# A change to a kernel

A Trainium2 kernel in raw Bass. Each change is traced through the code before it is run; then its result is given, and at the end why.

## The inputs

From the reference program:

~~~python
D_MODEL = 1024
BATCH = 1
SEQ = 512
DEPTH = 1
DEC_BATCH = 1
DEC_SEQ = 32
PAST_LEN = 512
CHUNK = 64
CONV_W = 4
EPS = 1e-6
DN_HEADS = 8
DN_DK = 128
DN_DV = 128
DN_QK = DN_HEADS * DN_DK
DN_V = DN_HEADS * DN_DV
DN_CONV_CH = 2 * DN_QK + DN_V
LRU_WIDTH = D_MODEL
LRU_BLOCKS = 8
LRU_BDIM = LRU_WIDTH // LRU_BLOCKS
LRU_C = 8.0
PEER_HEADS = 8
PEER_NKEYS = 128
PEER_N = PEER_NKEYS * PEER_NKEYS
PEER_DK = 128
PEER_DKH = PEER_DK // 2
PEER_TOPK = 16
PEER_TOKEN_BLOCK = 128
IN_SPLITS = (DN_CONV_CH, DN_V, LRU_WIDTH, LRU_WIDTH, D_MODEL, D_MODEL, DN_HEADS, DN_HEADS)
IN_COLS = DN_CONV_CH + DN_V + 2 * LRU_WIDTH + 2 * D_MODEL + 2 * DN_HEADS
kernel_name = "hybrid_gdn_rglru_peer_stream_step"
~~~

The reference program's inputs, by name, type and shape:

~~~text
x_prompt: float32 [1, 512, 1024]
x_sample: float32 [1, 32, 1024]
state_dn: float32 [1, 1, 8, 128, 128]
state_dn_conv: float32 [1, 1, 3, 3072]
state_lru_h: float32 [1, 1, 1024]
state_lru_conv: float32 [1, 1, 3, 1024]
w_in: float32 [1, 1024, 8208]
dn_conv_w: float32 [1, 4, 3072]
dn_a_log: float32 [1, 8]
dn_dt_bias: float32 [1, 8]
dn_norm_g: float32 [1, 128]
lru_conv_w: float32 [1, 4, 1024]
lru_conv_b: float32 [1, 1024]
lru_w_r: float32 [1, 8, 128, 128]
lru_b_r: float32 [1, 8, 128]
lru_w_i: float32 [1, 8, 128, 128]
lru_b_i: float32 [1, 8, 128]
lru_lambda: float32 [1, 1024]
w_branch_a: float32 [1, 1024, 1024]
w_branch_b: float32 [1, 1024, 1024]
w_out: float32 [1, 1024, 1024]
ln1_g: float32 [1, 1024]
ln2_g: float32 [1, 1024]
peer_w_q: float32 [1, 1024, 1024]
peer_keys: float32 [1, 8, 2, 128, 64]
peer_u: float32 [1, 16384, 1024]
peer_v: float32 [1, 16384, 1024]
final_g: float32 [1024]
~~~

## The kernel

This version passes the check below. Parts that the changes do not touch are left out, as marked.

~~~python
from contextlib import ExitStack
import concourse.bass as bass
import numpy as np
from concourse import mybir
F32 = mybir.dt.float32
I32 = mybir.dt.int32
U32 = mybir.dt.uint32
ALU = mybir.AluOpType
ACT = mybir.ActivationFunctionType
AX_X = mybir.AxisListType.X
ds = bass.ds
P = 128
D = 1024
KC = D // P
TP, TS = 512, 32
NT = TP + TS
HALF = NT // 2
NTILE = TP // P
H = 8
CW = 4
HIST = CW - 1
N1 = 2 * P
N2 = NT - N1
# ... lines 24 to 30 left out
LEVELS = 7
RING = 4
SLOTS = 8
# ... lines 34 to 40 stand in the diff
    with ctx:
        def sb(name, shape, dt=F32):
            return ctx.enter_context(nc.sbuf_tensor(name, shape, dt))
        def sem(name):
            return ctx.enter_context(nc.semaphore(name))
# ... lines 46 to 51 left out
        ln1 = sb("ln1", [P, KC])
# ... lines 53 to 64 left out
        w_ba = sb("w_ba", [P, KC, 2 * H])
# ... lines 66 to 78 left out
        lru_h1 = sb("lru_h1", [P, KC])
        RINGS = 8704
        TD = RINGS + 7 * 2 * D
        STATE = 34816
        TAIL = 39168
        WHI = TAIL + RING * KC * P
        W1 = KC * N1
        arena = sb("arena", [P, 47520])
        def view(at, *dims):
            n = int(np.prod(dims))
            v = arena[:, at:at + n]
            if len(dims) == 1:
                return v
            if len(dims) == 2:
                return v.rearrange("p (a b) -> p a b", b=dims[1])
            return v.rearrange("p (a b c) -> p a b c", b=dims[1], c=dims[2])
# ... lines 95 to 101 stand in the diff
        gelu_y = view(STATE - 4 * D, KC, N1)
        wr_v, wi_v = view(STATE - 2 * D, KC, P), view(STATE - D, KC, P)
        wring = [view(TAIL + s * KC * P, KC, P) for s in range(RING)]
        o1 = WHI + 2 * KC * P
        xpad = [view(o1 + s * 260, 260) for s in range(2)]
# ... lines 107 to 114 stand in the diff
        rmat, umat, qk = ct, pmat, dec
        o_sb, o_sq = nmat, pmat
        rqk = sb("rqk", [P, 2, H])
        ro = sb("ro", [P, H])
        state = {True: view(STATE, H, P), False: sb("state_s", [P, H, P])}
        x2 = view(STATE + D, D)
        n2 = [view(STATE + 2 * D, D), view(STATE - 2 * D, D)]
        gf = view(STATE - D, D)
        fin = view(STATE + 3 * D, D)
        assert STATE + 4 * D + 2 * P <= TAIL
        ring = [view(RINGS + s * 2 * D, 2 * D) for s in range(7)] + [view(STATE - 4 * D, 2 * D)]
        td = [view(T0, 6 * KC, P), view(TD, 6 * KC, P), view(TD, 6 * KC, P), view(TD, 6 * KC, P + TS)]
        assert TD + 6 * KC * (P + TS) <= STATE - 4 * D
        x2s = view(TD + 4 * KC * (P + TS), D)
        n2s = view(TD + 5 * KC * (P + TS), D)
        NB = KC * (P + TS)
        mix_b, n2t_b, q_b = ([view(j * NB, KC, n) for n in (P, P, P, P + TS)] for j in range(3))
        W2 = KC * N2
        NG = view(0, KC, NP2)
        LC, LA = view(KC * NP2, KC, N2), view(KC * NP2 + W2, KC, N2)
        o3 = KC * NP2 + 2 * W2
        VB = view(o3, KC // 2, N2)
        yc = [view(o3 + s * NP2, NP2) for s in range(2)]
        sg = [view(o3 + s * N2, N2) for s in range(2)]
        gy = [view(o3 + (2 + s) * N2, N2) for s in range(2)]
        stg = [view(o3 + 4 * N2 + s * (P + TS), P + TS) for s in range(3)]
        assert o3 + 4 * N2 + 3 * (P + TS) <= RINGS
# ... lines 142 to 171 left out
        ps = ctx.enter_context(nc.psum_tensor("ps", [P, 8, 512], F32))
# ... lines 173 to 175 left out
        chunk_in = [sem(f"chunk_in{s}") for s in range(RING)]
# ... lines 177 to 182 left out
        prod_ready = sem("prod_ready")
        prod_used = sem("prod_used")
# ... lines 185 to 192 left out
        lru_root = sem("lru_root")
        lru_step = sem("lru_step")
        lru_done = sem("lru_done")
        lru_ob_n = sem("lru_ob_n")
# ... lines 197 to 241 left out
        d_og = sem("d_og")
        d_rel = sem("d_rel")
# ... lines 244 to 249 stand in the diff
        ng_zero = sem("ng_zero")
        g_gate_mm = sem("g_gate_mm")
# ... lines 252 to 306 left out
        PARAMS = [(ident, "ident"), (upper, "upper"), (lvl, "lvl"), (fold, "fold"),
                  (iota16, "iota16"), (dn_w, "dn_conv_w"), (lru_w, "lru_conv_w"),
                  (lru_b, "lru_conv_b"), (b_r, "lru_b_r"), (b_i, "lru_b_i"), (lam, "lru_lambda"),
                  (h0, "state_lru_h"), (dn_hist, "state_dn_conv"), (lru_hist, "state_lru_conv"),
                  (dn_g, "dn_norm_g"), (w_ba, "w_ba")]
# ... lines 312 to 320 stand in the diff
        PICK_AT = (1, 4, 7)
        LAG = 1
# ... lines 323 to 325 left out
        PICKS = 19
# ... lines 327 to 331 left out
        def uses(k):
            return k * 16
# ... lines 334 to 346 left out
        def chain(eng, sem_, base, constant=None):
            n = [0]
            def link(ins):
                n[0] += 1
                ins.then_inc(sem_, 1)
                if constant is not None:
                    wait_apart(eng, sem_, base + n[0], constant)
                else:
                    eng.wait_ge(sem_, base + n[0])
            return link, n
# ... lines 357 to 373 left out
        def used_after(c):
            return sum(src not in ("g2", "gate") for src, _, _ in feed[:c + 1])
# ... lines 376 to 379 left out
        def landed(c):
            return uses(N_STREAM // RING + c // RING + 1)
# ... lines 382 to 398 left out
        def picks_at(kk, part):
            for n in range(LAG, NPICK):
                first = 12 * (n - LAG) if n < H else TOPK * (n - LAG)
# ... lines 402 to 407 stand in the diff
            return ps[0:L, 2 + 3 * g + j, :].rearrange("p (h i) -> p h i", h=HG)
        PA, PB, PC = range(3)
# ... lines 410 to 416 left out
        for u in range(NTILE):
            if u == 2:
                BG = stages
                stages += 87
                feed += [("stream", CH_LX + n, BG + n) for n in range(KC)]
                feed += [("gate", j, BG + 17) for j in range(2)]
                for first, at in ((CH_GA, 18), (CH_Z, 26), (CH_LY, 34)):
                    feed += [("stream", first + n, BG + at + n) for n in range(KC)]
                for n in range(KC):
                    feed += [("stream", CH_GB + n, BG + 44 + 2 * n), ("stream", CH_BB + n, BG + 45 + 2 * n)]
                feed += [("stream", CH_QKV + m, BG + 60 + m) for m in range(3 * KC)]
# ... lines 428 to 444 left out
        class Weave:
# ... lines 446 to 448 left out
            def to(self, stage):
                while self.at < stage:
                    for p in self.parts:
                        while p[0] == self.at:
                            p[0] = next(p[1], stages)
                            assert p[0] >= self.at
                    self.at += 1
        def trunk(delta, tail, second):
            parts = list(second)
            for u in range(NTILE):
                for t in (u, NTILE) if u == 3 else (u,):
                    parts += [delta(t, g, BD[t] + g) for g in range(2)]
                parts.append(tail(u, BT[u]))
            return Weave(parts)
# ... lines 463 to 467 left out
        def _(sp):
            for c in range(KC):
                sp.dma_start(x_t[:, c, :], a["x_t"][:, c, :]).then_inc(x_in[c], 16)
            sp.dma_start(ln1[:], a["ln1_g"]).then_inc(ln_in, 16)
            for s in range(RING):
                sp.dma_start(wring[s], a["stream"][s]).then_inc(chunk_in[s], 16)
# ... lines 474 to 477 left out
            for dst, name in ((alog, "dn_a_log"), (dtb, "dn_dt_bias")):
                sp.dma_start(dst[:], a[name].broadcast_to([P, H])).then_inc(params_in, 16)
# ... lines 480 to 490 stand in the diff
                        yield 0
                        sp.wait_ge(prod_ready, PR_BA)
# ... lines 493 to 501 left out
                    src, i, _ = feed[c]
                    w = wslot[c % RING]
                    if src == "stream":
                        sp.dma_start(w, a["stream"][i].rearrange("p k n -> p (k n)")).then_inc(chunk_in[c % RING], 16)
                    elif src == "gate":
                        sp.dma_start(w, (a["lru_w_r"], a["lru_w_i"])[i].rearrange("p k n -> p (k n)")
                                     ).then_inc(chunk_in[c % RING], 16)
                    elif src == "w_a":
                        sp.dma_start(w, a["w_a"][i].rearrange("p k n -> p (k n)")).then_inc(chunk_in[c % RING], 16)
                    elif src == "w_out":
                        sp.dma_start(w, a["w_out"][:, i, :]).then_inc(chunk_in[c % RING], 16)
                    elif src == "g2":
                        sp.dma_start(w, a["ln2_g"].broadcast_to([P, D])).then_inc(chunk_in[c % RING], 16)
                    elif src == "w_q":
                        sp.dma_start(w, a["w_q"][i].rearrange("p k n -> p (k n)")).then_inc(chunk_in[c % RING], 16)
                    else:
                        sp.dma_start(w, a["keys"].rearrange("p h n -> p (h n)")).then_inc(chunk_in[c % RING], 16)
            def loads():
# ... lines 520 to 523 left out
                sp.dma_start(gf, a["final_g"].broadcast_to([P, D])).then_inc(gf_in, 16)
                yield BG
                sp.wait_ge(sc_copied, 2)
                sp.wait_ge(n_spilled, 16)
                sp.dma_start(NG[:, :, HIST:HIST + N1], a["spill_n"][:, :, 0:N1]).then_inc(ng_in, 16)
                sp.dma_start(NG[:, :, SMP0:NP2], a["spill_n"][:, :, N1:N2]).then_inc(ng_in, 16)
                yield BT[2]
                sp.wait_ge(d_og, nth(2, 1))
                for s in range(3):
                    sp.wait_ge(stg_out[s], uses(2 * KC))
# ... lines 534 to 542 left out
            def put(q, row):
                sp.dma_start(a["spill3"][:, row, :], stg[q % 3]).then_inc(stg_out[q % 3], 16)
# ... lines 545 to 562 left out
            flow = Weave([loads(), weights(), spills()])
# ... lines 564 to 575 left out
            sp.wait_ge(y_out, uses(NTILE + 1))
            sp.wait_ge(small_out, uses(2))
            sp.wait_ge(dn_out, uses(2))
        @block.tensor
        def _(pe):
            def quads(first, last, shift, rhs):
                def body(i, first_quad):
                    for s in range(RING):
                        n = i * RING + s
                        pe.wait_ge(chunk_in[s], uses(i + 1))
                        if not first_quad:
                            pe.wait_ge(prod_used, n + (shift - 3))
                        for k in range(KC):
                            if first_quad and s == 0:
                                pe.wait_ge(n_ready, k + 1)
                            mm = pe.matmul(ps[:, s, 0:N1], wring[s][:, k, :], rhs[:, k, :],
                                           start=(k == 0), stop=(k == KC - 1))
                        mm.then_inc(prod_ready, 1)
                i0 = first // RING
                if first == 0:
                    body(0, True)
                    i0 = 1
                with pe.Fori(i0, last // RING) as i:
                    body(i, False)
            pe.wait_ge(ones_ready, 1)
            for c in range(KC):
                pe.wait_ge(sq_done, c + 1)
# ... lines 603 to 618 stand in the diff
                    pr = PR_GATE + 2 * n + j
                    pe.wait_ge(prod_used, pr - 3)
                    pe.matmul(ps[:, pr % 4, 0:N1], w[:, n, :], ob_t[:, n, :], start=True, stop=True
                              ).then_inc(prod_ready, 1)
# ... lines 623 to 632 stand in the diff
                S = state[L == P]
                qn, kn, vn = (act_of(t, j) for j in (3, 4, 5))
                def bank(j, n=L):
                    return bank_heads(g, j, n)
# ... lines 637 to 643 stand in the diff
                    pe.wait_ge(sc_copied, t)
                else:
                    pe.wait_ge(d_og, nth(t - 1, g))
                for i, h in enumerate(range(hs.start, hs.stop)):
# ... lines 648 to 654 left out
                for j, src in enumerate((sq_q, sq_k)):
                    for i in range(HG):
                        c = j * HG + i
                        mm = pe.matmul(ps[0:L, 2 + 3 * g + PC, c:c + 1], src[:, hs.start + i, 0:L], ones[:, 0:1],
# ... lines 659 to 738 left out
            def tail(u, b):
# ... lines 740 to 742 left out
                def product(n, i, rhs, bank):
# ... lines 744 to 747 left out
                    pe.wait_ge(chunk_in[c % RING], landed(c))
# ... lines 749 to 757 left out
                for k in range(KC):
# ... lines 759 to 761 left out
                    pe.wait_ge(chunk_in[c % RING], landed(c))
# ... lines 763 to 766 left out
                    for half in range(2):
                        cols = slice(half * 512, (half + 1) * 512)
# ... lines 769 to 791 left out
                pe.wait_ge(chunk_in[c % RING], landed(c))
# ... lines 793 to 808 left out
            def second_sums():
                def product(p, i, rhs, n):
                    c = group_at(i)
                    w = wslot[c % RING].rearrange("p (k n) -> p k n", n=P)
                    pe.wait_ge(chunk_in[c % RING], landed(c))
                    if p >= 6:
                        pe.wait_ge(*freed(p - 6))
                    for k in range(KC):
                        mm = pe.matmul(ps[:, group_bank(p), 0:n], w[:, k, :], rhs[:, k, :],
                                       start=(k == 0), stop=(k == KC - 1))
                    mm.then_inc(tw_used, 1)
                for n in range(KC):
                    yield BG + n
                    if n == 0:
                        pe.wait_ge(sc_copied, 2)
                        pe.wait_ge(ng_in, uses(2))
                        pe.wait_ge(ng_zero, 1)
                    product(n, n, NG, NP2)
                for n in range(KC):
                    yield BG + 10 + n
                    pe.wait_ge(conv_ready, CONVS + n + 1)
                    for j in range(2):
                        p, c = KC + 2 * n + j, group_at(KC + j)
                        w = wslot[c % RING].rearrange("p (k n) -> p k n", n=P)
                        pe.wait_ge(chunk_in[c % RING], landed(c))
                        pe.wait_ge(*freed(p - 6))
                        pe.matmul(ps[:, group_bank(p), 0:N2], w[:, n, :], LC[:, n, :], start=True, stop=True
                                  ).then_inc(g_gate_mm, 1)
                for n in range(3 * KC):
                    yield BG + 18 + n
                    product(3 * KC + n, KC + 2 + n, NG, NP2)
                for n in range(KC):
                    yield BG + 44 + 2 * n
                    product(6 * KC + 2 * n, 4 * KC + 2 + 2 * n, NG, NP2)
                    yield BG + 45 + 2 * n
                    if n == 0:
                        pe.wait_ge(g_b, KC)
                    product(6 * KC + 2 * n + 1, 4 * KC + 3 + 2 * n, LI, N2)
                for m in range(3 * KC):
                    yield BG + 60 + m
                    product(8 * KC + m, 6 * KC + 2 + m, NG, NP2)
            def second_lru():
                yield stages
            def open_sum(t):
                L = rows(t)
                src = x2s if t == NTILE else x2
                if t:
                    pe.wait_ge(fin_sq, t)
                for half in range(2):
                    mm = pe.matmul(ps[0:L, half, :], ident[0:L, 0:L], src[0:L, half * 512:(half + 1) * 512],
                                   start=True, stop=False)
                mm.then_inc(x2_taken, 1)
            def add_row(k):
                L = rows(k // P)
                pe.wait_ge(diag_ready, on_pe(k) + 1)
                for half in range(2):
                    mm = pe.matmul(ps[0:L, half, :], diag[on_pe(k) % NDIAG][:, 0:L],
# ... lines 866 to 872 stand in the diff
                k = kk - VLAG
                if k >= 0:
# ... lines 875 to 879 left out
        def _(act):
            def evac(j, pr, s, held):
                act.wait_ge(prod_ready, pr + 1)
# ... lines 883 to 885 left out
                act.copy(hist1[:, ds(j, 1), :].rearrange("p o n -> p (o n)"), ps[:, s, N1 - HIST:N1]
                         ).then_inc(prod_used, 1)
            def row(m, c):
                return m[:, ds(c, 1), :].rearrange("p o n -> p (o n)")
            for c in range(KC):
                act.wait_ge(x_in[c], 16)
                act.activation(sq_x[:, c, :], x_t[:, c, :], ACT.Square).then_inc(sq_done, 1)
            act.wait_ge(ssq_done, 1)
            act.wait_ge(bg_zero, 1)
            act.activation(rstd1[:, 0:N1], ps[:, 6, 0:N1], ACT.Sqrt, scale=1.0 / D, bias=eps_col[:, 0:1]
                           ).then_inc(root_done, 1)
            act.activation(rstd1[:, N1:NT], ps[:, 7, 0:N2], ACT.Sqrt, scale=1.0 / D, bias=eps_col[:, 0:1]
                           ).then_inc(root_done, 1)
            def conv_group(first, last, pr0, silu):
                def post(j, slot):
                    act.wait_ge(conv_ready, j + 1)
                    n = j - first
                    act.activation(arena_pair(n), ycv[slot].rearrange("p (t n) -> p t n", t=2), ACT.Silu
                                   ).then_inc(conv_used, 1)
                def quad(i, first_quad):
                    for s in range(RING):
                        j = i * RING + s
                        evac(j, j + (pr0 - first), s, first > 0 or not first_quad or s > 1)
# ... lines 909 to 911 left out
                if last - first > RING:
                    with act.Fori(first // RING + 1, last // RING) as i:
                        quad(i, False)
                if silu:
                    post(last - 1, 1)
# ... lines 917 to 932 stand in the diff
            act.wait_ge(sp_abs, 1)
            act.activation(spl[:, :], spl[:, :], ACT.Exp, scale=-1.0).then_inc(sp_abs, 1)
# ... lines 935 to 937 left out
            act.activation(beta[:, :, :], bg[:, :, 0:H], ACT.Sigmoid).then_inc(sp_log, 1)
            group(CH_LY, lambda n, s: act.activation(row(gelu_y, n), ps[:, s, 0:N1], ACT.Gelu_apprx_tanh
                                                     ).then_inc(prod_used, 1))
            for n in range(KC):
                for s, (dst, b) in enumerate(((lru_a, b_r), (lru_i, b_i))):
                    pr = PR_GATE + 2 * n + s
# ... lines 944 to 963 stand in the diff
            def delta(t, g, b):
                L, NL, E = rows(t), levels(t), solved(t)
                hs = GROUPS[g][1]
                q, k = act_of(t, 3), act_of(t, 4)
                def bank(j, n=L):
# ... lines 969 to 975 stand in the diff
                    act.wait_ge(conv_used, 6 * KC)
                    for s in range(3):
                        act.wait_ge(stg_out[s], uses(2 * KC))
# ... lines 979 to 986 left out
                for i, h in enumerate(range(hs.start, hs.stop)):
# ... lines 988 to 1000 left out
                for i, h in enumerate(range(hs.start, hs.stop)):
# ... lines 1002 to 1025 left out
            def tail(u, b):
# ... lines 1027 to 1070 left out
            def second_sums():
# ... lines 1072 to 1079 left out
                def through(j, n, q, p, c, func):
                    act.wait_ge(tw_used, group_done(c))
                    if q >= 3:
                        act.wait_ge(stg_out[q % 3], uses(q // 3))
                    x = ps[:, group_bank(p), :]
                    act.activation(td[2][:, j * KC + n, :], x[:, HIST:HIST + P], func)
                    act.activation(stg[q % 3][:, 0:P], x[:, HIST + P:HIST + N1], func)
                    act.activation(stg[q % 3][:, P:P + TS], x[:, SMP0:NP2], func).then_inc(g_evac, 1)
# ... lines 1088 to 1102 left out
                for n in range(KC):
# ... lines 1104 to 1109 left out
                    act.activation(gy[n % 2][:, N1:N2], x[:, SMP0:NP2], ACT.Gelu_apprx_tanh).then_inc(g_evac, 1)
                for n in range(KC):
# ... lines 1112 to 1117 left out
                    act.activation(sg[n % 2][:, N1:N2], x[:, SMP0:NP2], ACT.Sigmoid).then_inc(g_evac, 1)
                def silu(m):
                    q = 3 * KC + m
                    act.wait_ge(conv_ready, CONVS + KC + m + 1)
                    act.wait_ge(stg_out[q % 3], uses(q // 3))
                    y = yc[m % 2]
                    act.activation(td[2][:, q, :], y[:, 0:P], ACT.Silu)
                    act.activation(stg[q % 3][:, 0:P], y[:, P:N1], ACT.Silu)
                    act.activation(stg[q % 3][:, P:P + TS], y[:, YS0:YS0 + TS], ACT.Silu).then_inc(conv_used, 1)
# ... lines 1127 to 1132 left out
            def second_lru():
                yield BG + 20
                act.wait_ge(g_gate, 2 * KC)
                for half in range(2):
                    if half:
                        yield BG + 21
                    for n in range(4 * half, 4 * half + 4):
                        ins = act.activation(LT[:, n, :], LA[:, n, :], ACT.Tanh, scale=cn[:, n:n + 1])
                    ins.then_inc(g_tanh, 1)
                for half in range(2):
                    yield BG + 22 + half
                    act.wait_ge(g_tanh, half + 1)
                    for n in range(4 * half, 4 * half + 4):
                        ins = act.activation(LA[:, n, :], LA[:, n, :], ACT.Exp, scale=cn[:, n:n + 1])
                    ins.then_inc(g_exp, 1)
                for half in range(2):
                    yield BG + 26 + half
# ... lines 1150 to 1155 stand in the diff
            def finish_sums(t):
                L = rows(t)
                acc = ps[0:L, 0:2, :].rearrange("p b n -> p (b n)")
                if not mixed(t):
                    act.wait_ge(slot_free, on_pe(min((t + 1) * P, NS)))
                    if t:
                        act.wait_ge(y_out, uses(t))
# ... lines 1163 to 1165 left out
            def finish_root(t):
                L = rows(t)
                act.wait_ge(fin_sq, t + 1)
                act.activation(ssum[0:L, 1:2], ssum[0:L, 0:1], ACT.Sqrt, scale=1.0 / D,
# ... lines 1170 to 1173 left out
            def diag_pair(u):
# ... lines 1175 to 1184 left out
                for k in (2 * u, 2 * u + 1):
                    if on_dve(k):
                        continue
                    n = on_pe(k)
                    if n >= NDIAG:
# ... lines 1190 to 1196 stand in the diff
            for kk in range(NS + VLAG + 6):
                t, k = ends(kk)
# ... lines 1199 to 1205 left out
                flow.to(stage_at(kk))
# ... lines 1207 to 1213 left out
        def _(pool):
            pool.wait_ge(lru_done, 1)
# ... lines 1216 to 1230 left out
        def _(dve):
            def row(m, c):
                return m[:, ds(c, 1), :].rearrange("p o n -> p (o n)")
# ... lines 1234 to 1239 left out
            for part, cols in enumerate((slice(0, N1), slice(N1, NT))):
                dve.wait_ge(root_done, part + 1)
# ... lines 1242 to 1248 stand in the diff
            def conv(j, w, s, held, bias=None, dst=None):
                dve.wait_ge(pad_ready, j + 1)
# ... lines 1251 to 1255 left out
                else:
                    ins = dve.tensor_scalar(y, x[:, 0:N1], w[:, 0:1], bias, ALU.mult, ALU.add)
                for k in range(1, CW):
# ... lines 1259 to 1261 left out
                    ins = dve.scalar_tensor_tensor(out=out, in0=x[:, k:k + N1], scalar=w[:, k:k + 1],
                                                   in1=y, op0=ALU.mult, op1=ALU.add)
                ins.then_inc(conv_ready, 1)
            with dve.Fori(0, N_LX // 2) as i:
                for s in range(2):
                    n = i * 2 + s
                    conv(n, row(lru_w, n), s, False, lru_b[:, ds(n, 1)], row(ob_t, n))
# ... lines 1269 to 1274 left out
            dve.tensor_tensor(spx[:, KC:].rearrange("p (t h) -> p t h", h=H), bg[:, :, H:2 * H],
                              dtb[:, :].unsqueeze(1).broadcast_to([P, NTILE + 1, H]), ALU.add).then_inc(sp_x, 1)
            dve.wait_ge(sp_log, 2)
            dve.scalar_tensor_tensor(out=spx[:, :], in0=spx[:, :], scalar=0.0, in1=spl[:, :],
                                     op0=ALU.max, op1=ALU.add).then_inc(sp_sum, 1)
            dve.wait_ge(sp_sum, 1)
            dve.tensor_scalar(cn[:, :], spx[:, 0:KC], -LRU_C, None, ALU.mult)
            dve.scalar_tensor_tensor(out=glog[:, :].rearrange("p (t h) -> p t h", h=H),
                                     in0=spx[:, KC:].rearrange("p (t h) -> p t h", h=H), scalar=-1.0,
                                     in1=alog[:, :].unsqueeze(1).broadcast_to([P, NTILE + 1, H]),
                                     op0=ALU.mult, op1=ALU.mult).then_inc(g_ready, 1)
            with dve.Fori(0, KC // 2) as i:
                for s in range(2):
                    n = i * 2 + s
                    dve.wait_ge(lru_exp, n + 1)
                    dve.tensor_tensor(lru_v[s], row(lru_a, n), row(lru_a, n), ALU.mult).then_inc(lru_sq, 1)
# ... lines 1291 to 1318 stand in the diff
                for s in range(2):
                    conv(i * 2 + s, row(dn_w, i * 2 + (s - N_LX)), s, True)
# ... lines 1321 to 1323 left out
            def over(col, L, n):
                return col.unsqueeze(2).broadcast_to([L, HG, n])
            def each(m, L):
                return m.unsqueeze(1).broadcast_to([L, HG, L])
            def delta(t, g, b):
# ... lines 1329 to 1390 left out
                for i, h in enumerate(range(hs.start, hs.stop)):
                    ins = dve.scalar_tensor_tensor(out=rmat[0:L, h, :], in0=bank(PB)[:, i, :],
# ... lines 1393 to 1397 left out
                for i, h in enumerate(range(hs.start, hs.stop)):
                    ins = dve.scalar_tensor_tensor(out=S[:, h, :], in0=S[:, h, :], scalar=gam[:, h, L - 1:L],
                                                   in1=bank(PB, P)[:, i, :], op0=ALU.mult, op1=ALU.add)
                ins.then_inc(d_s, 1)
                yield b + E + 7
                dve.wait_ge(d_or, nth(t, g))
# ... lines 1404 to 1409 stand in the diff
                                         in1=z[:, hs, :], op0=ALU.mult, op1=ALU.mult).then_inc(d_og, 1)
            def tail(u, b):
# ... lines 1412 to 1414 left out
                for j, (lo, hi) in enumerate(spans(u)):
# ... lines 1416 to 1421 left out
                    dve.tensor_tensor(mix[:, lo:hi, :], mix[:, lo:hi, :], unit_of(u, 1)[:, lo:hi, :], ALU.add
# ... lines 1423 to 1428 left out
                dve.wait_ge(xt_in, uses(u + 1))
                dve.tensor_tensor(x2, ps[:, 5:7, :].rearrange("p b n -> p (b n)"), x2, ALU.add).then_inc(x2_ready, 1)
                if u == 3:
                    dve.wait_ge(xs_in, 16)
                    dve.tensor_tensor(x2s[0:TS, :], ps[0:TS, 2:4, :].rearrange("p b n -> p (b n)"), x2s[0:TS, :],
                                      ALU.add).then_inc(x2_ready, 1)
# ... lines 1435 to 1442 left out
                dve.wait_ge(chunk_in[c % RING], landed(c))
# ... lines 1444 to 1451 left out
            def second_sums():
                def conv(j, p, w):
# ... lines 1454 to 1464 left out
                    for k in range(1, CW):
                        ins.then_inc(conv_step, 1)
                        dve.wait_ge(conv_step, (CONVS + j) * HIST + k)
                        if j < KC and k == CW - 1:
                            dve.scalar_tensor_tensor(out=LC[:, j, 0:N1], in0=x[:, k:k + N1], scalar=w[:, k:k + 1],
                                                     in1=y[:, 0:N1], op0=ALU.mult, op1=ALU.add)
                            ins = dve.scalar_tensor_tensor(out=LC[:, j, N1:N2], in0=x[:, SMP0:NP2], scalar=w[:, k:k + 1],
                                                           in1=y[:, YS0:YS0 + TS], op0=ALU.mult, op1=ALU.add)
                        else:
                            ins = dve.scalar_tensor_tensor(out=y[:, 0:n], in0=x[:, k:k + n], scalar=w[:, k:k + 1],
# ... lines 1475 to 1489 left out
                for n in range(KC):
# ... lines 1491 to 1494 left out
                    dve.wait_ge(stg_out[q % 3], uses(q // 3))
                    x, gate_b = ps[:, group_bank(6 * KC + 2 * n + 1), :], sg[n % 2]
                    dve.tensor_tensor(td[2][:, KC + n, :], x[:, 0:P], gate_b[:, 0:P], ALU.mult)
                    dve.tensor_tensor(stg[q % 3], x[:, P:N2], gate_b[:, P:N2], ALU.mult).then_inc(g_bb, 1)
# ... lines 1499 to 1501 left out
            def second_lru():
                flat = [m.rearrange("p a n -> p (a n)") for m in (VB,)][0]
                def half_of(m, half):
                    return m[:, 4 * half:4 * half + 4, :].rearrange("p a n -> p (a n)")
                for half in range(2):
                    yield BG + 24 + half
                    dve.wait_ge(g_exp, half + 1)
                    dve.tensor_tensor(flat, half_of(LA, half), half_of(LA, half), ALU.mult).then_inc(g_sq, 1)
                    dve.tensor_tensor(half_of(LI, half), half_of(LI, half), half_of(LC, half), ALU.mult
                                      ).then_inc(g_mul, 1)
                    dve.wait_ge(g_sq, half + 1)
                    dve.scalar_tensor_tensor(out=half_of(LT, half), in0=flat, scalar=1.0, in1=half_of(LT, half),
                                             op0=ALU.add, op1=ALU.mult).then_inc(g_one, 1)
                    if half == 0:
                        dve.wait_ge(g_one, 1)
                for half in range(2):
                    yield BG + 28 + half
                    dve.wait_ge(g_root, half + 1)
                    dve.wait_ge(g_mul, half + 1)
                    dve.tensor_tensor(half_of(LI, half), half_of(LI, half), half_of(LT, half), ALU.mult
                                      ).then_inc(g_in, 1)
                for n in range(KC):
                    yield BG + 30 + n // 2
                    dve.wait_ge(g_in, n // 4 + 1)
                    dve.tensor_tensor_scan(LA[:, n, 0:N1], LA[:, n, 0:N1], LI[:, n, 0:N1], lru_h1[:, n:n + 1],
                                           ALU.mult, ALU.add)
                    dve.tensor_tensor_scan(LA[:, n, N1:N2], LA[:, n, N1:N2], LI[:, n, N1:N2], h0[:, n:n + 1],
                                           ALU.mult, ALU.add).then_inc(g_scan, 1)
                yield BG + 34
                dve.wait_ge(g_scan, KC)
                dve.tensor_copy(lru_last[:, :, 0:1], LA[:, :, N1 - 1:N1])
                dve.tensor_copy(lru_last[:, :, 1:2], LA[:, :, N2 - 1:N2]).then_inc(g_last, 1)
# ... lines 1534 to 1548 left out
            def pick_halves(n):
                t, h = divmod(n, H)
                link, made = chain(dve, pick_step, n * PICKS)
                dve.wait_ge(sc_copied, min(t + 1, NTILE))
                src = scores_sb[:, :, h, :] if t < NTILE else scores_s[:, :, h, :]
# ... lines 1554 to 1560 left out
            def pick_top(n, done):
                link, made = chain(dve, pick_step, n * PICKS + done)
# ... lines 1563 to 1566 left out
            def pick_experts(n, done):
                link, made = chain(dve, pick_step, n * PICKS + done)
# ... lines 1569 to 1588 left out
            def dot(k):
                t, s = k // P, k % SLOTS
                if k == NTILE * P:
                    dve.wait_ge(packed, uses(QUARTERS))
                dve.wait_ge(row_in[s], uses(k // SLOTS + 1))
                ins = dve.tensor_tensor_reduce(ring[s][:, 0:D], ring[s][:, 0:D], n2p if t == NTILE else n2[t % 2],
                                               1.0, 0.0, ALU.mult, ALU.add, dots[k // 2 % 4][:, k % 2:k % 2 + 1])
                if k % 2:
                    ins.then_inc(dot_ready, 1)
            def add_row(k):
                t = k // P
                v, w = ring[k % SLOTS][:, D:2 * D], share[k // 2 % 4][:, k % 2:k % 2 + 1]
                dve.wait_ge(share_ready, k // 2 + 1)
                if on_pe(k) - on_pe(t * P) == k - t * P:
                    if t:
                        dve.wait_ge(y_out, uses(t))
                    dve.tensor_scalar(fin, v, w, None, ALU.mult).then_inc(row_added, 1)
                else:
                    dve.wait_ge(row_added, k - on_pe(k))
                    dve.scalar_tensor_tensor(out=fin, in0=v, scalar=w, in1=fin, op0=ALU.mult, op1=ALU.add
                                             ).then_inc(row_added, 1)
            def join(t):
# ... lines 1611 to 1613 left out
                dve.tensor_tensor(fin, ps[:, 0:2, :].rearrange("p b n -> p (b n)"), fin, ALU.add).then_inc(fin_copy, 1)
            def finish(t):
                L = rows(t)
                dve.wait_ge(fin_root, t + 1)
                dve.reciprocal(ssum[0:L, 2:3], ssum[0:L, 1:2]).then_inc(fin_step, 1)
                dve.wait_ge(fin_step, t + 1)
# ... lines 1620 to 1626 stand in the diff
            made = 0
            for kk in range(NS + VLAG + 6):
                t, k = ends(kk)
# ... lines 1630 to 1637 left out
                flow.to(stage_at(kk))
                for n in picks_at(kk, 0):
                    made = pick_halves(n)
                for n in picks_at(kk, 1):
                    made = pick_top(n, made)
                for n in picks_at(kk, 2):
                    made = pick_experts(n, made)
# ... lines 1645 to 1666 left out
_OUTS = {"y": (NT, D), "tails": (P, 4 * KC, 2 * HIST), "lru_last": (P, KC, 2), "dn_p": (P, H, P),
         "dn_s": (P, H, P)}
_SPILL = {"spill_n": (P, KC, N2), "spill3": (P, 6 * KC, P + TS)}
def kernel(**inputs):
# ... lines 1671 to 1674 left out
    at = np.cumsum([0, 3 * D, D, D, D, D, D])
    part = [w_in[:, at[n]:at[n + 1]] for n in range(6)]
    qkv, z, lx, ly, ga, gb = part
    arrays = _constants()
# ... lines 1679 to 1685 stand in the diff
    arrays["ln1_g"] = _features(v["ln1_g"][0])
    arrays["dn_conv_w"] = _features(v["dn_conv_w"][0])
# ... lines 1688 to 1700 left out
    arrays["ln2_g"], arrays["final_g"] = v["ln2_g"], v["final_g"].reshape(1, D)
# ... lines 1702 to 1722 left out
~~~

## The check

Each version is built for the chip and then run in the instruction-level simulator with its race detector on. The run must end, and the outputs must be finite and agree with the reference within bounds. A version can fail by a data race, a semaphore race, a deadlock, NaN or inf, wrong values, a read of memory that it has not written, or a refusal by the build. The simulator fills memory that was never written with NaN and refuses most reads of bytes that still belong to an earlier tile.

## Change 1, to the kernel above

~~~diff
--- before.py
+++ after.py
@@ -34,7 +34,7 @@
 NEG = -3.0e38
 QUARTERS = P // TS
 SPREAD = H // QUARTERS
-GROUP_CHUNKS = {"lx": KC, "ly": KC, "ga": KC, "gb": KC, "z": KC, "branch_b": KC, "qkv": 3 * KC}
+GROUP_CHUNKS = {"lx": KC, "ly": KC, "qkv": 3 * KC, "gb": KC, "ga": KC, "z": KC, "branch_b": KC}
 N_STREAM = sum(GROUP_CHUNKS.values())
 def trunk_program(nc, a, o):
     ctx = ExitStack()
@@ -95,7 +95,7 @@
         T0 = RINGS
         LRU = T0 + 6 * D
         x_t = view(LRU, KC, NT)
-        n_t = view(0, KC, NT)
+        n_a, n_b = view(WHI, KC, N1), view(0, KC, N2)
         sq_x = view(TD, KC, NT)
         ob_t, lru_a, lru_i, lru_th = (view(LRU + j * W1, KC, N1) for j in range(4))
         assert LRU + 4 * W1 == TD
@@ -107,8 +107,8 @@
         ycv = [view(o1 + 520 + s * N1, N1) for s in range(2)]
         lru_v = ycv
         rstd1 = view(o1 + 520, NT)
+        both_tiles = arena[:, T0:T0 + 2 * (TD - T0)].rearrange("p (t x) -> p t x", t=2)
         def pair(j, n):
-            both_tiles = arena[:, T0:T0 + 2 * (TD - T0)].rearrange("p (t x) -> p t x", t=2)
             return both_tiles[:, :, ds(n * P + j * D, P)]
         dec, gam, nmat, ct, tinv, tinvt, pmat, kend = (view(k * D, H, P) for k in range(8))
         sq_q, sq_k = tinv, tinvt
@@ -244,6 +244,7 @@
         d_kq = sem("d_kq")
         d_qk = sem("d_qk")
         tw_used = sem("tw_used")
+        rest_act = sem("rest_act")
         n_spilled = sem("n_spilled")
         ln_in = sem("ln_in")
         ng_in = sem("ng_in")
@@ -312,9 +313,9 @@
         N_PARAMS = 16 * (len(PARAMS) + 4)
         SHIFT = 2 * KC
         starts = np.cumsum([0] + list(GROUP_CHUNKS.values())).tolist()
-        CH_LX, CH_LY, CH_GA, CH_GB, CH_Z, CH_BB, CH_QKV, CH_BA = starts
-        PR_GATE = CH_GA
-        PR_GA, PR_GB, PR_Z, PR_BB, PR_QKV, PR_BA = (c + SHIFT for c in starts[2:])
+        CH_LX, CH_LY, CH_QKV, CH_GB, CH_GA, CH_Z, CH_BB, CH_BA = starts
+        PR_GATE = CH_QKV
+        PR_QKV, PR_GB, PR_GA, PR_Z, PR_BB, PR_BA = (c + SHIFT for c in starts[2:])
         N_LX = KC
         CONVS = N_LX + 3 * KC
         NPAIR = TOPK // 2
@@ -402,6 +403,11 @@
                 if kk == first + PICK_AT[part]:
                     return [n]
             return []
+        N_REST = CH_BA - CH_GB
+        def rest_at(i):
+            return max(0, (i - 3) * 44 // (N_REST - 4))
+        def rest_ps(i):
+            return ps[:, i % 4 // 2, i % 2 * N1:i % 2 * N1 + N1]
         def group_bank(p):
             return 2 + p % 6
         def bank_heads(g, j, L):
@@ -480,11 +486,11 @@
             sp.dma_start(state[False][:], a["state_dn"]).then_inc(state_in, 16)
             for n in range(RING, N_STREAM):
                 m = n - RING
-                sp.wait_ge(prod_ready, m + 1 + (SHIFT if m >= CH_GA else 0))
+                sp.wait_ge(prod_ready, m + 1 + (SHIFT if m >= CH_QKV else 0))
                 sp.dma_start(wring[n % RING], a["stream"][n]).then_inc(chunk_in[n % RING], 16)
                 if n == RING + 3:
                     sp.wait_ge(n_ready, 2 * KC)
-                    sp.dma_start(a["spill_n"], n_t[:, :, N1:NT]).then_inc(n_spilled, 16)
+                    sp.dma_start(a["spill_n"], n_b).then_inc(n_spilled, 16)
             def weights():
                 for c in range(len(feed)):
                     if c < RING:
@@ -603,16 +609,17 @@
                 pe.matmul(ps[:, 6, 0:N1], ones[:, :], sq_x[:, c, 0:N1], start=(c == 0), stop=(c == KC - 1))
                 mm = pe.matmul(ps[:, 7, 0:N2], ones[:, :], sq_x[:, c, N1:NT], start=(c == 0), stop=(c == KC - 1))
             mm.then_inc(ssq_done, 1)
-            quads(0, CH_LY, 0, n_t[:, :, 0:N1])
+            quads(0, CH_LY, 0, n_a)
             pe.wait_ge(n_ready, 2 * KC)
             pe.wait_ge(params_in, N_PARAMS)
             for t in range(NTILE + 1):
                 n = rows(t)
                 for c in range(KC):
-                    mm = pe.matmul(ps[0:n, 4, t * 16:(t + 1) * 16], n_t[:, c, t * P:t * P + n], w_ba[:, c, :],
+                    src = n_a[:, c, t * P:t * P + n] if t < 2 else n_b[:, c, (t - 2) * P:(t - 2) * P + n]
+                    mm = pe.matmul(ps[0:n, 4, t * 16:(t + 1) * 16], src, w_ba[:, c, :],
                                    start=(c == 0), stop=(c == KC - 1))
             mm.then_inc(ba_done, 1)
-            quads(CH_LY, CH_GA, 0, n_t[:, :, 0:N1])
+            quads(CH_LY, CH_QKV, 0, n_a)
             for n in range(KC):
                 pe.wait_ge(conv_ready, n + 1)
                 for j, w in enumerate((wr_v, wi_v)):
@@ -623,10 +630,20 @@
             pe.wait_ge(g_ready, 1)
             pe.matmul(ps[:, 5, 0:(NTILE + 1) * H], upper[:, :], glog[:, :], start=True, stop=True
                       ).then_inc(gcum_mm, 1)
-            quads(CH_GA, CH_BB, SHIFT, n_t[:, :, 0:N1])
-            pe.wait_ge(lru_ob_n, KC)
-            quads(CH_BB, CH_QKV, SHIFT, lru_i)
-            quads(CH_QKV, CH_BA, SHIFT, n_t[:, :, 0:N1])
+            quads(CH_QKV, CH_GB, SHIFT, n_a)
+            def rest():
+                for i in range(N_REST):
+                    yield rest_at(i)
+                    c = CH_GB + i
+                    pe.wait_ge(chunk_in[c % RING], uses(c // RING + 1))
+                    pe.wait_ge(prod_used, c + SHIFT - 3)
+                    if c == CH_BB:
+                        pe.wait_ge(lru_ob_n, KC)
+                    rhs = lru_i if c >= CH_BB else n_a
+                    for k in range(KC):
+                        mm = pe.matmul(rest_ps(i), wring[c % RING][:, k, :], rhs[:, k, :],
+                                       start=(k == 0), stop=(k == KC - 1))
+                    mm.then_inc(prod_ready, 1)
             def delta(t, g, b):
                 L, NL, E = rows(t), levels(t), solved(t)
                 hs = GROUPS[g][1]
@@ -637,7 +654,7 @@
                 yield b
                 if t == 0:
                     pe.wait_ge(gcum_ready, 1)
-                    pe.wait_ge(prod_used, PR_BA)
+                    pe.wait_ge(prod_used, PR_GB)
                 elif t == 2:
                     pe.wait_ge(conv_ready, 2 * CONVS)
                 elif t < NTILE:
@@ -866,7 +883,7 @@
                                    ring[k % SLOTS][:, D + half * 512:D + (half + 1) * 512],
                                    start=False, stop=on_pe(k + 1) == on_pe(min((k // P + 1) * P, NS)))
                 mm.then_inc(slot_free, 1)
-            flow = trunk(delta, tail, (second_sums(), second_lru()))
+            flow = trunk(delta, tail, (rest(), second_sums(), second_lru()))
             flow.to(FIRST)
             for kk in range(NS + VLAG):
                 flow.to(stage_at(kk))
@@ -917,16 +934,11 @@
             def arena_pair(n):
                 return pair(3, n)
             def group(ch0, body):
-                pr0 = ch0 + (SHIFT if ch0 >= CH_GA else 0)
+                pr0 = ch0
                 with act.Fori(0, KC // RING) as i:
                     for s in range(RING):
                         act.wait_ge(prod_ready, i * RING + (pr0 + s + 1))
                         body(i * RING + s, s)
-            def through(j, func):
-                def body(n, s):
-                    act.activation(pair(j, n), ps[:, s, 0:N1].rearrange("p (t n) -> p t n", t=2), func
-                                   ).then_inc(prod_used, 1)
-                return body
             conv_group(0, N_LX, CH_LX, False)
             act.wait_ge(sp_x, 1)
             act.activation(spl[:, :], spx[:, :], ACT.Abs).then_inc(sp_abs, 1)
@@ -944,20 +956,16 @@
                     act.wait_ge(prod_ready, pr + 1)
                     act.activation(row(dst, n), ps[:, pr % 4, 0:N1], ACT.Sigmoid, bias=b[:, ds(n, 1)]
                                    ).then_inc(prod_used, 1)
-            act.wait_ge(prod_used, PR_GA)
+            act.wait_ge(prod_used, PR_QKV)
             act.wait_ge(g_ready, 1)
             for n in range(KC):
                 act.activation(row(lru_th, n), row(lru_a, n), ACT.Tanh, scale=cn[:, ds(n, 1)]).then_inc(lru_tanh, 1)
             for n in range(KC):
                 act.wait_ge(lru_tanh, n + 1)
                 act.activation(row(lru_a, n), row(lru_a, n), ACT.Exp, scale=cn[:, ds(n, 1)]).then_inc(lru_exp, 1)
-            group(CH_GA, through(0, ACT.Sigmoid))
             for n in range(KC):
                 act.wait_ge(lru_one, n + 1)
                 act.activation(row(lru_th, n), row(lru_th, n), ACT.Sqrt, scale=-1.0).then_inc(lru_root, 1)
-            group(CH_GB, through(1, ACT.Sigmoid))
-            group(CH_Z, through(2, ACT.Silu))
-            act.wait_ge(prod_used, PR_QKV)
             conv_group(N_LX, CONVS, PR_QKV, True)
             act.wait_ge(gcum_ready, 1)
             act.activation(gam_col[:, :, :], gcum[:, :, :], ACT.Exp).then_inc(gam_ready, 1)
@@ -969,7 +977,6 @@
                     return bank_heads(g, j, n)
                 yield b
                 if t == 0:
-                    act.wait_ge(prod_ready, PR_BA)
                     act.wait_ge(conv_used, 3 * KC)
                     act.wait_ge(n_spilled, 16)
                 elif t == 2:
@@ -1150,6 +1157,12 @@
                     act.wait_ge(g_one, half + 1)
                     m = LT[:, 4 * half:4 * half + 4, :]
                     act.activation(m, m, ACT.Sqrt, scale=-1.0).then_inc(g_root, 1)
+            def rest():
+                for i, (j, func) in enumerate(((1, ACT.Sigmoid), (0, ACT.Sigmoid), (2, ACT.Silu))):
+                    yield rest_at(KC * i + KC - 1) + 2
+                    act.wait_ge(prod_used, PR_GB + KC * (i + 1))
+                    m = both_tiles[:, :, j * D:(j + 1) * D]
+                    act.activation(m, m, func).then_inc(rest_act, 1)
             def pick_gates(n):
                 act.wait_ge(shift_ready, n + 1)
                 act.activation(gexp[:, :], gexp[:, :], ACT.Exp).then_inc(gate_exp, 1)
@@ -1190,7 +1203,7 @@
                         act.wait_ge(slot_free, n - NDIAG + 1)
                     act.activation(diag[n % NDIAG][:, 0:L], eye, ACT.Identity, scale=share[u % 4][:, k % 2:k % 2 + 1]
                                    ).then_inc(diag_ready, 1)
-            flow = trunk(delta, tail, (second_sums(), second_lru()))
+            flow = trunk(delta, tail, (rest(), second_sums(), second_lru()))
             flow.to(FIRST)
             for n in range(LAG):
                 pick_gates(n)
@@ -1242,7 +1255,7 @@
                 dve.reciprocal(rstd1[:, cols], rstd1[:, cols]).then_inc(rstd_done, 1)
                 dve.wait_ge(rstd_done, part + 1)
                 for c in range(KC):
-                    dve.scalar_tensor_tensor(out=n_t[:, c, cols], in0=x_t[:, c, cols], scalar=ln1[:, c:c + 1],
+                    dve.scalar_tensor_tensor(out=(n_a, n_b)[part][:, c, :], in0=x_t[:, c, cols], scalar=ln1[:, c:c + 1],
                                              in1=rstd1[:, cols], op0=ALU.mult, op1=ALU.mult).then_inc(n_ready, 1)
             dve.wait_ge(rstd_done, 2)
             dve.wait_ge(params_in, N_PARAMS)
@@ -1291,28 +1304,35 @@
                     dve.wait_ge(lru_sq, n + 1)
                     dve.scalar_tensor_tensor(out=row(lru_th, n), in0=lru_v[s], scalar=1.0, in1=row(lru_th, n),
                                              op0=ALU.add, op1=ALU.mult).then_inc(lru_one, 1)
-            with dve.Fori(0, KC) as n:
-                A, I = row(lru_a, n), row(lru_i, n)
-                link, made = chain(dve, lru_step, n * 3)
-                link(dve.tensor_tensor(I, I, row(ob_t, n), ALU.mult))
-                dve.wait_ge(lru_root, n + 1)
-                link(dve.tensor_tensor(I, I, row(lru_th, n), ALU.mult))
-                link(dve.tensor_tensor_scan(A, A, I, 0.0, ALU.mult, ALU.add))
-                dve.tensor_tensor(I, A, row(gelu_y, n), ALU.mult).then_inc(lru_ob_n, 1)
-                assert made[0] == 3
-            dve.wait_ge(lru_ob_n, KC)
-            dve.tensor_copy(lru_h1[:, :].unsqueeze(2), lru_a[:, :, N1 - 1:N1]).then_inc(lru_done, 1)
+            def first_lru():
+                for n in range(KC):
+                    yield 2 + 3 * n
+                    A, I = lru_a[:, n, :], lru_i[:, n, :]
+                    link, made = chain(dve, lru_step, n * 3)
+                    link(dve.tensor_tensor(I, I, ob_t[:, n, :], ALU.mult))
+                    dve.wait_ge(lru_root, n + 1)
+                    link(dve.tensor_tensor(I, I, lru_th[:, n, :], ALU.mult))
+                    link(dve.tensor_tensor_scan(A, A, I, 0.0, ALU.mult, ALU.add))
+                    dve.tensor_tensor(I, A, gelu_y[:, n, :], ALU.mult).then_inc(lru_ob_n, 1)
+                    assert made[0] == 3
+                dve.wait_ge(lru_ob_n, KC)
+                dve.tensor_copy(lru_h1[:, :].unsqueeze(2), lru_a[:, :, N1 - 1:N1]).then_inc(lru_done, 1)
             dve.wait_ge(gcum_mm, 1)
             dve.tensor_copy(gcum[:, :, :], ps[:, 5, 0:(NTILE + 1) * H].rearrange("p (t h) -> p t h", h=H)
                             ).then_inc(gcum_ready, 1)
-            dve.wait_ge(prod_used, PR_BB)
-            with dve.Fori(0, KC // RING) as i:
-                for s in range(RING):
-                    n = i * RING + s
-                    dve.wait_ge(prod_ready, n + (PR_BB + 1))
-                    gb = pair(1, n)
-                    dve.tensor_tensor(gb, ps[:, s, 0:N1].rearrange("p (t n) -> p t n", t=2), gb, ALU.mult
-                                      ).then_inc(prod_used, 1)
+            def rest():
+                for i in range(N_REST):
+                    yield rest_at(i) + 1
+                    if i == 0:
+                        dve.wait_ge(prod_used, PR_GB)
+                    dve.wait_ge(prod_ready, PR_GB + i + 1)
+                    x = rest_ps(i).rearrange("p (t n) -> p t n", t=2)
+                    if i < 3 * KC:
+                        dve.tensor_copy(pair((1, 0, 2)[i // KC], i % KC), x).then_inc(prod_used, 1)
+                    else:
+                        if i == 3 * KC:
+                            dve.wait_ge(rest_act, 1)
+                        dve.tensor_tensor(pair(1, i % KC), x, pair(1, i % KC), ALU.mult).then_inc(prod_used, 1)
             for s in range(2):
                 conv(N_LX + s, dn_w[:, s, :], s, False)
             with dve.Fori(N_LX // 2 + 1, CONVS // 2) as i:
@@ -1404,6 +1424,8 @@
                 dve.reciprocal(ro[0:L, hs], ro[0:L, hs]).then_inc(d_orr, 1)
                 yield b + E + 10
                 dve.wait_ge(d_otr, nth(t, g))
+                if t == 0:
+                    dve.wait_ge(rest_act, 3)
                 if t == 3:
                     dve.wait_ge(gz_in, 16)
                 dve.scalar_tensor_tensor(out=z[:, hs, :], in0=bank(PA, P)[:, :, 0:L], scalar=dn_g[:, 0:1],
@@ -1620,7 +1642,7 @@
                 dve.wait_ge(gf_in, 16)
                 dve.scalar_tensor_tensor(out=fin[0:L, :], in0=fin[0:L, :], scalar=ssum[0:L, 2:3],
                                          in1=gf[0:L, :], op0=ALU.mult, op1=ALU.mult).then_inc(y_ready, 1)
-            flow = trunk(delta, tail, (second_sums(), second_lru()))
+            flow = trunk(delta, tail, (rest(), second_sums(), second_lru(), first_lru()))
             flow.to(FIRST)
             for n in range(LAG):
                 pick_experts(n, pick_top(n, pick_halves(n)))
@@ -1679,7 +1701,7 @@
     arrays["x_t"] = _features(np.concatenate([v["x_prompt"][0], v["x_sample"][0]], 0))
     arrays["x_prompt"], arrays["x_sample"] = v["x_prompt"][0], v["x_sample"][0]
     arrays["stream"] = np.concatenate([_chunks(w) for w in (
-        lx, ly, ga, gb, z, v["w_branch_b"][0], qkv)], 0)
+        lx, ly, qkv, gb, ga, z, v["w_branch_b"][0])], 0)
     arrays["w_a"], arrays["w_q"] = _chunks(v["w_branch_a"][0]), _chunks(v["peer_w_q"][0])
     arrays["w_ba"] = np.ascontiguousarray(w_in[:, at[6]:].reshape(KC, P, 2 * H).transpose(1, 0, 2))
     arrays["w_out"] = np.ascontiguousarray(v["w_out"][0].reshape(KC, P, D).transpose(1, 0, 2))
~~~

### Trace

1. The hunks, in order.
- `GROUP_CHUNKS` reordered. Starts: lx 0, ly 8, qkv 16, gb 40, ga 48, z 56, branch_b 64, end 72.
- `n_t` becomes `n_a` at `WHI` and `n_b` at 0.
- `both_tiles` hoisted out of `pair`.
- New semaphore `rest_act`.
- With `SHIFT` 16: `PR_GATE` 16, `PR_QKV` 32, `PR_GB` 56, `PR_GA` 64, `PR_Z` 72, `PR_BB` 80, `PR_BA` 88.
- `N_REST` 32, `rest_at`, `rest_ps` (PSUM banks 0 and 1).
- SP: the refill wait shifts from `CH_QKV`; the spill reads `n_b`.
- PE: the first quads and the `w_ba` product read `n_a`/`n_b`.
- PE: qkv quads come earlier; gb, ga, z and branch_b move into a woven `rest()`.
- PE `delta(0)` waits for `prod_used` 56; `rest()` joins `trunk`.
- ACT: `through` and three `group` calls removed; the wait before Tanh becomes `PR_QKV`; `prod_ready, PR_BA` dropped from `delta`; `rest()` added, incrementing `rest_act`.
- DVE: the norm writes `n_a`/`n_b`; the LRU loop becomes `first_lru()`; `rest()` evacuates `rest_ps`; `delta(0)` waits for `rest_act` 3.
- Host: the stream is reordered.

2. Host order lx, ly, qkv, gb, ga, z, branch_b equals the dictionary order. The SP refill for m = 16 waits for `prod_ready` 33: 16 products, 16 gates, then chunk 16. For m = 40 it waits for 57, which PE `rest` i = 0 gives. The counts agree.

3. Does `n_a` overlap anything? `WHI` = 39168 + 4096 = 43264 and `n_a` holds 8 × 256 = 2048 elements, ending at 45312 = `o1`, where `xpad` starts. `n_b` is 0..2303 (N2 = 288). It lies under `dec`, `gam`, `nmat`; ACT `delta(0)` keeps `n_spilled` 16. DVE writes both before `n_ready`; `quads` waits for `n_ready` k+1 and the `w_ba` product for 16. For t = 4, `n_b[:, c, 256:288]` is in range. `wslot` is defined in lines left out, so its use of the `WHI` range is not settled here.

4. `rest_ps(i)`: i = 0 is bank 0 columns 0:256, i = 1 bank 0 columns 256:512, i = 2 bank 1 columns 0:256, i = 3 bank 1 columns 256:512, i = 4 bank 0 again. PE waits `prod_used, c + SHIFT - 3` = 53 + i. DVE evacuation of product j raises `prod_used` to 57 + j. So product i waits for the evacuation of i − 4, the same bytes: i = 4 needs 57, i = 31 needs 84 (j = 27). The reuse of bytes is closed by that wait.

5. Is the bank shared while a read is in flight? Product 1 waits only for `prod_used` 54. DVE's `tensor_copy` of product 0 waits for `prod_ready` 57 and reads bank 0 columns 0:256, all 128 partitions, while PE may write columns 256:512 of bank 0. No semaphore stands between them. `rest_at` gives 0 for i = 0..3, so the four products issue back to back. The Trainium skill, "PSUM — Partial Sum Buffer", states that two engines on one bank and quadrant collide even on disjoint columns. The same pattern repeats for i = 2/3 and every later pair. A bank conflict exists in the code, provided the run reaches `rest()`. The `start=True` of product 1 clears bits only, and product 0's group is finished by then.

6. First product against the last qkv evacuations. qkv chunk c uses bank c % 4. Product 0 needs `prod_used` 53, chunk 36, the last in bank 0; `evac` increments once on its history copy. Product 1 needs 54, product 2 needs 55, which covers chunk 37 in bank 1. These reuses are ordered.

7. DVE order before the weave. `def rest()` emits nothing where it stands. The sequence is: the `lru_sq`/`lru_one` loop, `gcum` copy, the qkv `conv` calls, then `trunk`. ACT: Tanh, Exp, Sqrt waiting for `lru_one` n+1, then `conv_group(N_LX, CONVS, PR_QKV, True)`. `lru_one` needs only `lru_exp`. PE qkv quads wait for `prod_used` from ACT `evac`, which comes after Sqrt. No cycle forms there. The later `act.wait_ge(prod_used, PR_QKV)` is removed; the wait before Tanh, `PR_GA` before, is now `PR_QKV`, with value 32.

8. `lru_v = ycv`. DVE writes `lru_v[s]` and reads it under `lru_sq`; the last read increments `lru_one` 8. The next write of `ycv` is `conv(N_LX + s, ...)`, which waits for `pad_ready` from ACT `evac`, issued after `act.wait_ge(lru_one, 8)`. That chain orders the write after the read.

9. Do the LRU buffers live long enough? `LRU` = 8704 + 6144 = 14848, four buffers of 2048 end at 23040 = `TD`. `pair(3, n)` writes offsets 3072..6143 of each half: 11776..14847 and 26112..29183. `gelu_y` starts at 30720. No overlap. `first_lru` runs at stages 2, 5, …, 23. PE needs `lru_ob_n` 8 at i = 24, stage 21 × 44 // 28 = 33. DVE has issued it by stage 23, and `lru_root` is complete before the weave.

10. `pair(1, ·)` is 9728..10751 and 24064..25087. Earlier contents: `x_t` (14848..19199) and `sq_x` (23040..27391), whose readers finished before `ssq_done`. ACT `rest`: i = 0 at `rest_at(7) + 2` = 8 waits for `prod_used` 64; DVE issues j = 7 at stage 7. i = 1 at 18 + 2 = 20 waits for 72; i = 2 at 31 + 2 = 33 waits for 80, DVE j = 23 at stage 32. DVE j = 24 at stage 34 waits for `rest_act` 1. The slices and functions match the old ones: Sigmoid on 1 and 0, Silu on 2. The in-place operand is a 3-D SBUF pattern, legal for ACT.

11. Is `prod_used` ambiguous? ACT increments to 56, DVE afterwards; `dve.wait_ge(prod_used, PR_GB)` at i = 0 orders the two producers.

12. Can `rest_act` 3 block DVE? DVE `delta(0)` waits for it at stage `b + E + 10`; ACT gives it at stage 33, after DVE stage 32. With `LEVELS` 7 the wait must fall after stage 32, otherwise DVE waits for its own later copy. `BD` and `solved` are left out. The last product sits at stage 44, its multiply at 45, and `tail(0)` reads unit 1 afterwards; its waits and banks are mostly left out. SP issues chunk 71 after `prod_ready` 84 and only then the weave of `loads`, `weights`, `spills`, so `tail(0)` weights arrive late; `weights` already waited for `PR_BA`.

13. `delta` uses banks 2..7 and `rest` banks 0 and 1, so the two woven parts stay apart. Whether `tail(0)` reads the Sigmoid of `pair(0)` and the last multiplies in order rests on `d_og` following `rest_act` 3 and on DVE chains in lines left out.

14. Weighing. The counts of `prod_ready`, `prod_used` and `rest_act` close. The printed fault is step 5: PE writes one half of a bank while DVE reads the other with nothing ordering them, from the first stage of the weave and on every pair. It comes before the stage-dependent risks of steps 12 and 13. The half-bank layout looks deliberate and a byte-level check would accept it, which leaves a real chance of a pass, but the bank rule is broken by the printed lines. The forecast is a data race by PSUM bank conflict.

Verdict before the run: it fails with a data race (chance of passing: 36 in 100).

### Result

The version failed with a data race.

~~~text
PsumBankConflict: PSUM bank conflict (core 0): DVE READ(ps) and the earlier PE WRITE(ps) both use PSUM bank 0, partitions 0-31, and nothing orders them: the earlier instruction is PE instruction #409 and engine DVE is only synchronized with PE instructions through #401.
Prior Instruction I-1054 :  PE Matmult out=[dt.float32@ps_set+256:[[4096, 128], [1, 256]]] in=[dt.float32@arena_set+45056:[[47520, 128], [1, 256]], dt.float32@arena_set+41088:[[47520, 128], [1, 128]]] start_tensor_calc=False stop_tensor_calc=True tile_size=(128, 128) tile_position=(0, 0)  update:S[prod_ready]++1
Current Instruction I-12454 : DVE TensorCopy wait:S[prod_ready]>=57 out=[dt.float32@arena_set+9728:[[47520, 128], [14336, 2], [1, 128]]] in=[dt.float32@ps_set:[[4096, 128], [1, 256]]]  update:S[prod_used]++1
~~~

## Trying a fix

Step 5 found this fault. DVE's `TensorCopy` is product 0's evacuation, waiting for `prod_ready` 57; PE #409, at `ps_set+256`, writes product 1 in bank 0. DVE knows PE only through #401. Each product needs its own bank, with reuse and stages spaced by two products.

~~~diff
--- before.py
+++ after.py
@@ -406,7 +406,7 @@
         N_REST = CH_BA - CH_GB
         def rest_at(i):
-            return max(0, (i - 3) * 44 // (N_REST - 4))
+            return max(i // 2, (i - 3) * 44 // (N_REST - 4))
         def rest_ps(i):
-            return ps[:, i % 4 // 2, i % 2 * N1:i % 2 * N1 + N1]
+            return ps[:, i % 2, 0:N1]
         def group_bank(p):
             return 2 + p % 6
@@ -637,5 +637,5 @@
                     c = CH_GB + i
                     pe.wait_ge(chunk_in[c % RING], uses(c // RING + 1))
-                    pe.wait_ge(prod_used, c + SHIFT - 3)
+                    pe.wait_ge(prod_used, c + SHIFT - 1)
                     if c == CH_BB:
                         pe.wait_ge(lru_ob_n, KC)
~~~

Product i waits for `prod_used` 55 + i, exactly the evacuation of i − 2, so PE and DVE never share a bank unordered. The tighter wait risks deadlock: stages now begin 0, 0, 1, 1, 2, 3, so no product precedes the stage of the evacuation it needs. From i = 5 all stages stay unchanged, `rest_act` included. A later fault in the left-out `delta`, `tail` or `wslot` lines remains the main risk. Chance of passing: 80 in 100.

The patched version passed the check.

The run confirms that a whole bank for each of the two products in flight and a wait for the evacuation of i − 2 remove the conflict, and that the moved stages do not deadlock in the simulator; the patched version was not run on a chip. The patch cures the fault. That each product "needs its own bank" is the choice of this patch: the rule asks only that two engines' accesses to one bank and quadrant never run at the same time. It gives up some run-ahead: PE may be two products ahead of DVE, not four, and products 2, 3 and 4 stand one stage later. No hunk was tested alone.

## Why change 1 failed

The rule is from the Trainium skill, "PSUM — Partial Sum Buffer": two engines on one bank and quadrant collide even on disjoint columns, with an error status and wrong reads. On a chip the run would go wrong whenever the two accesses overlap in time. Before the change the `- 3` distance was enough, because in `quads` each of four products has its own bank, `ps[:, s, 0:N1]`.

The trace in hindsight. Step 5 decided it, naming the exact pair, bank and missing order; step 4 supplied the arithmetic. One step is partly false: step 10 lists `x_t` among the earlier contents of `pair(1, ·)` and says its readers finished before `ssq_done`. But 14848..19199 meets neither range of `pair(1, ·)`, and DVE's norm reads `x_t` after `rstd_done`, which follows `ssq_done`. The verdict did not rest on it.

Steps 3, 12 and 13 rested on left-out lines (`wslot`, `BD`, `solved`, the waits of `tail(0)`). The patched version differs from the failing one only in `rest_at`, `rest_ps` and one PE wait, and its stages from i = 5 on are the same, so it keeps `rest_act` 3 and the `n_a` placement. Its pass settles those doubts for the simulator only. Step 14 allowed that "a byte-level check would accept it"; the message shows the check works by bank and partitions.

To carry over. When a change packs several matmul outputs into one PSUM bank, check that each write into the bank is ordered against every read or write by another engine in the same bank and quadrant, not only against the accesses to the same columns. A wait distance taken from a one-bank-per-slot ring must be recounted per bank, and in woven code the stages must be recounted with it.
